# Two-half PSUM buffering of the gMLP spatial product between the tensor and vector engines

A Trainium2 kernel in raw Bass, reviewed for correctness before it was run.

## The reference

~~~python
import jax
import jax.numpy as jnp
from jax import lax
import numpy as np
D_MODEL = 1024
BATCH = 1
SEQ = 128
DEPTH = 2
DEC_BATCH = 1
DEC_SEQ = 1024
PAST_LEN = 128
GRID_W = 64
HEAD_DIM = 64
ATT_HEADS = 8
ATT_KV_HEADS = 2
ATT_GROUP = ATT_HEADS // ATT_KV_HEADS
ATT_WIDTH = ATT_HEADS * HEAD_DIM
KV_WIDTH = ATT_KV_HEADS * HEAD_DIM
M_HEADS = 4
M_DIM = 64
M_WIDTH = M_HEADS * M_DIM
G_GROUPS = 4
G_WIDTH = D_MODEL - ATT_WIDTH - M_WIDTH
CHUNK = 128
Q_BLOCK = 128
D_FF = 4 * D_MODEL
ROPE_BASE = 10000.0
EPS = 1e-6
DEEPNORM_ALPHA = (2 * DEPTH) ** 0.25
DEEPNORM_BETA = (8 * DEPTH) ** -0.25
PROJ_SIZES = (ATT_WIDTH, KV_WIDTH, KV_WIDTH, M_WIDTH, M_WIDTH, M_WIDTH, M_WIDTH, 4 * M_HEADS, G_WIDTH, G_WIDTH)
PROJ_WIDTH = ATT_WIDTH + 2 * KV_WIDTH + 4 * M_WIDTH + 4 * M_HEADS + 2 * G_WIDTH
kernel_name = "hybrid_diffusion_prefix_step"
def layer_norm(x, g, b):
    xf = x.astype(jnp.float32)
    mu = jnp.mean(xf, axis=-1, keepdims=True)
    var = jnp.mean(jnp.square(xf - mu), axis=-1, keepdims=True)
    y = (xf - mu) * lax.rsqrt(var + EPS) * g.astype(jnp.float32) + b.astype(jnp.float32)
    return y.astype(x.dtype)
def rms_norm(x, g):
    xf = x.astype(jnp.float32)
    y = xf * lax.rsqrt(jnp.mean(jnp.square(xf), axis=-1, keepdims=True) + EPS) * g.astype(jnp.float32)
    return y.astype(x.dtype)
def rope_1d(x, ang):
    cos = jnp.cos(ang)[None, :, None, :]
    sin = jnp.sin(ang)[None, :, None, :]
    xa, xb = jnp.split(x.astype(jnp.float32), 2, axis=-1)
    return jnp.concatenate([xa * cos - xb * sin, xa * sin + xb * cos], axis=-1).astype(x.dtype)
def axial_rope(x, rows):
    r, cidx = jnp.meshgrid(jnp.arange(rows, dtype=jnp.float32), jnp.arange(GRID_W, dtype=jnp.float32), indexing='ij')
    n_freq = HEAD_DIM // 4
    inv = ROPE_BASE ** (-jnp.arange(n_freq, dtype=jnp.float32) / n_freq)
    ang_r = r.reshape(-1)[:, None] * inv[None, :]
    ang_c = cidx.reshape(-1)[:, None] * inv[None, :]
    half = HEAD_DIM // 2
    return jnp.concatenate([rope_1d(x[..., :half], ang_r), rope_1d(x[..., half:], ang_c)], axis=-1)
def blocked_attention(q, k, v):
    B, T = q.shape[0], q.shape[1]
    nb = T // Q_BLOCK
    qb = q.reshape(B, nb, Q_BLOCK, ATT_KV_HEADS, ATT_GROUP, HEAD_DIM).transpose(1, 0, 2, 3, 4, 5)
    scale = HEAD_DIM ** -0.5
    def one_block(qblk):
        s = jnp.einsum('bqkgd,bskd->bkgqs', qblk, k).astype(jnp.float32) * scale
        p = jax.nn.softmax(s, axis=-1).astype(v.dtype)
        return jnp.einsum('bkgqs,bskd->bqkgd', p, v)
    o = lax.map(one_block, qb)
    return o.transpose(1, 0, 2, 3, 4, 5).reshape(B, T, ATT_WIDTH)
def mlstm_scan(q, k, v, ig, lf, state):
    B, T, H, D = q.shape
    nc = T // CHUNK
    to_c = lambda a: a.reshape(B, nc, CHUNK, H, D).transpose(1, 0, 3, 2, 4)
    to_cg = lambda a: a.reshape(B, nc, CHUNK, H).transpose(1, 0, 3, 2)
    mask = jnp.tril(jnp.ones((CHUNK, CHUNK), dtype=bool))
    def step(carry, inp):
        C, n, m = carry
        qc, kc, vc, ic, fc = inp
        b = jnp.cumsum(fc, axis=-1)
        logw = jnp.where(mask, b[..., :, None] - b[..., None, :] + ic[..., None, :], -jnp.inf)
        m_t = jnp.maximum(b + m[..., None], jnp.max(logw, axis=-1))
        w = jnp.exp(logw - m_t[..., None])
        s = jnp.einsum('bhtd,bhsd->bhts', qc, kc) * w
        inter = jnp.exp(b + m[..., None] - m_t)
        num = jnp.einsum('bhts,bhse->bhte', s, vc) + inter[..., None] * jnp.einsum('bhtd,bhde->bhte', qc, C)
        den = jnp.sum(s, axis=-1) + inter * jnp.einsum('bhtd,bhd->bht', qc, n)
        h = num / jnp.maximum(jnp.abs(den), jnp.exp(-m_t))[..., None]
        m_new = m_t[..., -1]
        decay = jnp.exp(b[..., -1] + m - m_new)
        wk = jnp.exp(b[..., -1:] - b + ic - m_new[..., None])
        C_new = decay[..., None, None] * C + jnp.einsum('bhs,bhsd,bhse->bhde', wk, kc, vc)
        n_new = decay[..., None] * n + jnp.einsum('bhs,bhsd->bhd', wk, kc)
        return (C_new, n_new, m_new), h
    state = tuple(s.astype(jnp.float32) for s in state)
    final, hs = lax.scan(step, state, (to_c(q), to_c(k), to_c(v), to_cg(ig), to_cg(lf)))
    return hs.transpose(1, 0, 3, 2, 4).reshape(B, T, H, D), final
def mlstm_bidir(q, k, v, o_pre, gates, state_f, state_b):
    B, T = q.shape[0], q.shape[1]
    flip = lambda a: jnp.flip(a, axis=1)
    h_f, st_f = mlstm_scan(q, k, v, gates[:, :, 0], jax.nn.log_sigmoid(gates[:, :, 1]), state_f)
    h_b, st_b = mlstm_scan(flip(q), flip(k), flip(v), flip(gates[:, :, 2]),
                           flip(jax.nn.log_sigmoid(gates[:, :, 3])), state_b)
    h = (h_f + flip(h_b)).reshape(B, T, M_WIDTH)
    return jax.nn.sigmoid(o_pre.astype(jnp.float32)) * h, st_f, st_b
def gmlp_spatial(u, v, ln_g, ln_b, ws, bs):
    B, T, _ = v.shape
    vn = layer_norm(v, ln_g, ln_b)
    vr = vn.reshape(B, T // CHUNK, CHUNK, G_GROUPS, G_WIDTH // G_GROUPS)
    s = jnp.einsum('gts,bcsgd->bctgd', ws, vr) + bs.T[None, None, :, :, None]
    return u * s.reshape(B, T, G_WIDTH)
def modulation(cv, w_mod, b_mod):
    return (jax.nn.silu(cv) @ w_mod + b_mod)[:, None, :]
def trunk_layer(x, mod, p, ctx=None):
    (w_in, q_g, k_g, gate_b, gln_g, gln_b, g_ws, g_bs, w_out, ln1_g, ln1_b, w_ff1, w_ff2, ln2_g, ln2_b) = p
    sh1, sc1, g1, sh2, sc2, g2 = jnp.split(mod, 6, axis=-1)
    B, T, _ = x.shape
    h = x * (1 + sc1) + sh1
    z = h @ w_in
    splits = np.cumsum(PROJ_SIZES)[:-1].tolist()
    qa, ka, va, qm, km, vm, om, gm, ug, vg = jnp.split(z, splits, axis=-1)
    qa = rms_norm(qa.reshape(B, T, ATT_HEADS, HEAD_DIM), q_g)
    ka = rms_norm(ka.reshape(B, T, ATT_KV_HEADS, HEAD_DIM), k_g)
    va = va.reshape(B, T, ATT_KV_HEADS, HEAD_DIM)
    qm = qm.reshape(B, T, M_HEADS, M_DIM).astype(jnp.float32)
    km = km.reshape(B, T, M_HEADS, M_DIM).astype(jnp.float32) * (M_DIM ** -0.5)
    vm = vm.reshape(B, T, M_HEADS, M_DIM).astype(jnp.float32)
    gates = gm.reshape(B, T, 4, M_HEADS).astype(jnp.float32) + gate_b.astype(jnp.float32)
    if ctx is None:
        q_att, k_all, v_all = qa, ka, va
        zero = (jnp.zeros((B, M_HEADS, M_DIM, M_DIM), jnp.float32),
                jnp.zeros((B, M_HEADS, M_DIM), jnp.float32),
                jnp.zeros((B, M_HEADS), jnp.float32))
        st_f, st_b = zero, zero
    else:
        k_c, v_c, st_f, st_b = ctx
        rows = T // GRID_W
        q_att = axial_rope(qa, rows)
        k_all = jnp.concatenate([k_c.astype(x.dtype), axial_rope(ka, rows)], axis=1)
        v_all = jnp.concatenate([v_c.astype(x.dtype), va], axis=1)
    att = blocked_attention(q_att, k_all, v_all)
    m_out, st_f_new, st_b_new = mlstm_bidir(qm, km, vm, om, gates, st_f, st_b)
    g_out = gmlp_spatial(ug, vg, gln_g, gln_b, g_ws, g_bs)
    y = jnp.concatenate([att, m_out.astype(x.dtype), g_out], axis=-1) @ w_out
    x = layer_norm(DEEPNORM_ALPHA * x + g1 * y, ln1_g, ln1_b)
    h2 = x * (1 + sc2) + sh2
    f = jnp.square(jax.nn.relu(h2 @ w_ff1)) @ w_ff2
    x = layer_norm(DEEPNORM_ALPHA * x + g2 * f, ln2_g, ln2_b)
    if ctx is None:
        return x, (ka, va, st_f_new, st_b_new)
    return x, None
def setup_inputs(seed: int = 0) -> dict:
    key = jax.random.key(seed)
    ks = jax.random.split(key, 32)
    nrm = lambda k, shape, s: jax.random.normal(k, shape, jnp.float32) * s
    D = D_MODEL
    gate_off = jnp.array([0.0, 3.0, 0.0, 3.0], jnp.float32)[None, :, None]
    return {
        "x_prompt": nrm(ks[0], (BATCH, SEQ, D), 1.0),
        "x_sample": nrm(ks[1], (DEC_BATCH, DEC_SEQ, D), 1.0),
        "c": nrm(ks[2], (DEC_BATCH, D), 1.0),
        "cache_attn_k": nrm(ks[3], (DEC_BATCH, DEPTH, PAST_LEN, ATT_KV_HEADS, HEAD_DIM), 1.0),
        "cache_attn_v": nrm(ks[4], (DEC_BATCH, DEPTH, PAST_LEN, ATT_KV_HEADS, HEAD_DIM), 1.0),
        "state_mlstm_C": nrm(ks[5], (DEC_BATCH, DEPTH, 2, M_HEADS, M_DIM, M_DIM), 0.1),
        "state_mlstm_n": nrm(ks[6], (DEC_BATCH, DEPTH, 2, M_HEADS, M_DIM), 0.1),
        "state_mlstm_m": nrm(ks[7], (DEC_BATCH, DEPTH, 2, M_HEADS), 0.5),
        "c_ctx": nrm(ks[8], (D,), 1.0),
        "w_mod": nrm(ks[9], (DEPTH, D, 6 * D), 0.5 * D ** -0.5),
        "b_mod": nrm(ks[10], (DEPTH, 6 * D), 0.1),
        "w_in": nrm(ks[11], (DEPTH, D, PROJ_WIDTH), D ** -0.5),
        "q_norm_g": 1.0 + nrm(ks[12], (DEPTH, HEAD_DIM), 0.1),
        "k_norm_g": 1.0 + nrm(ks[13], (DEPTH, HEAD_DIM), 0.1),
        "mlstm_gate_b": gate_off + nrm(ks[14], (DEPTH, 4, M_HEADS), 0.3),
        "gmlp_ln_g": 1.0 + nrm(ks[15], (DEPTH, G_WIDTH), 0.1),
        "gmlp_ln_b": nrm(ks[16], (DEPTH, G_WIDTH), 0.02),
        "gmlp_ws": nrm(ks[17], (DEPTH, G_GROUPS, CHUNK, CHUNK), CHUNK ** -0.5),
        "gmlp_bs": 1.0 + nrm(ks[18], (DEPTH, G_GROUPS, CHUNK), 0.1),
        "w_out": nrm(ks[19], (DEPTH, D, D), DEEPNORM_BETA * D ** -0.5),
        "ln1_g": 1.0 + nrm(ks[20], (DEPTH, D), 0.1),
        "ln1_b": nrm(ks[21], (DEPTH, D), 0.02),
        "w_ff1": nrm(ks[22], (DEPTH, D, D_FF), D ** -0.5),
        "w_ff2": nrm(ks[23], (DEPTH, D_FF, D), DEEPNORM_BETA * D_FF ** -0.5),
        "ln2_g": 1.0 + nrm(ks[24], (DEPTH, D), 0.1),
        "ln2_b": nrm(ks[25], (DEPTH, D), 0.02),
    }
def reference(x_prompt, x_sample, c, cache_attn_k, cache_attn_v, state_mlstm_C, state_mlstm_n, state_mlstm_m,
              c_ctx, w_mod, b_mod, w_in, q_norm_g, k_norm_g, mlstm_gate_b, gmlp_ln_g, gmlp_ln_b, gmlp_ws, gmlp_bs,
              w_out, ln1_g, ln1_b, w_ff1, w_ff2, ln2_g, ln2_b):
    xp, xs = x_prompt, x_sample
    ks_, vs_, Cs_, ns_, ms_ = [], [], [], [], []
    for l in range(DEPTH):
        p = (w_in[l], q_norm_g[l], k_norm_g[l], mlstm_gate_b[l], gmlp_ln_g[l], gmlp_ln_b[l], gmlp_ws[l],
             gmlp_bs[l], w_out[l], ln1_g[l], ln1_b[l], w_ff1[l], w_ff2[l], ln2_g[l], ln2_b[l])
        mod_ctx = modulation(c_ctx[None, :], w_mod[l], b_mod[l])
        xp, (k_l, v_l, sf, sb) = trunk_layer(xp, mod_ctx, p)
        ks_.append(k_l)
        vs_.append(v_l)
        Cs_.append(jnp.stack([sf[0], sb[0]], axis=1))
        ns_.append(jnp.stack([sf[1], sb[1]], axis=1))
        ms_.append(jnp.stack([sf[2], sb[2]], axis=1))
        mod_lat = modulation(c, w_mod[l], b_mod[l])
        ctx = (cache_attn_k[:, l], cache_attn_v[:, l],
               (state_mlstm_C[:, l, 0], state_mlstm_n[:, l, 0], state_mlstm_m[:, l, 0]),
               (state_mlstm_C[:, l, 1], state_mlstm_n[:, l, 1], state_mlstm_m[:, l, 1]))
        xs, _ = trunk_layer(xs, mod_lat, p, ctx)
    new_attn_k = jnp.stack(ks_, axis=1)
    new_attn_v = jnp.stack(vs_, axis=1)
    new_mlstm_C = jnp.stack(Cs_, axis=1)
    new_mlstm_n = jnp.stack(ns_, axis=1)
    new_mlstm_m = jnp.stack(ms_, axis=1)
    return (xp, xs, new_attn_k, new_attn_v, new_mlstm_C, new_mlstm_n, new_mlstm_m)
_drawn_inputs = setup_inputs
def setup_inputs(seed=0):
    import zlib
    import numpy as np
    out = dict(_drawn_inputs(seed))
    spreads = {}
    factors = {'cache_attn_k': 8.0,
     'cache_attn_v': 8.0,
     'state_mlstm_C': 8.0,
     'state_mlstm_n': 8.0,
     'state_mlstm_m': 8.0,
     'q_norm_g': 8.0,
     'gmlp_ln_g': 3.964,
     'gmlp_ln_b': 8.0,
     'gmlp_bs': 4.636}
    for name, (base, spread) in spreads.items():
        noise = np.random.default_rng([zlib.crc32(name.encode()), seed]).standard_normal(out[name].shape)
        drawn = base * np.exp(spread * noise) if base else spread * noise
        out[name] = jnp.asarray(drawn.astype(out[name].dtype))
    for name, factor in factors.items():
        out[name] = (out[name] * factor).astype(out[name].dtype)
    return out
~~~

## The kernel before

This version passed the check below.

Parts that the change does not touch are left out, as marked.

~~~python
from contextlib import ExitStack
import numpy as np
import concourse.bass as bass
from concourse import mybir
ALU = mybir.AluOpType
ACT = mybir.ActivationFunctionType
AX = mybir.AxisListType
F32 = mybir.dt.float32
F32R = mybir.dt.float32r
P = 128
D = 1024
KT = D // P
SEQ = 128
DEC_SEQ = 1024
NS = DEC_SEQ // P
NT = NS + 1
TOK = NT * P
GRP = 3 * P
NL = 2
HD = 64
HQ, HKV = 8, 2
HG = HQ // HKV
MH = 4
FF = 4 * D
HC = 4 * P
NFF = FF // HC
W = 512
EPS = 1e-6
M_SCALE = HD ** -0.5
ALPHA = (2 * NL) ** 0.25
NEG = -1e30
ZQM, ZKM, ZVM, ZOM, ZUG = 0, 256, 512, 768, 1024
ZW = 1280
ZQ, ZK, ZV = 0, 0, 128
SLOTS = 8
G_IN, G_OUT, G_FF = 5, 2, 2 * NFF
GROUPS = G_IN + G_OUT + G_FF
RAW = 4
ROWS = 36
VE = HD + 1
PV = 2 * VE
NG = 2 * NT
N_E = 2 * (NS * NT + 1)
SCORES_AT = {1: 1, 3: 2, 6: 3}
PREP = ((0, 1), (), (2,), ())
PASSES = 6
FREED = (1, 1, 2, 2, 6, 6, 6, 5, 5)
N_P = 2 * NS * PASSES + 2
N_A = 2 * NS * 3
START = 8
NSLOT = 11
NCH = 4
CHUNKS = NL * 3 * NCH
HALVES = ((0, 1, 2, 3), (6, 7, 8, 9), (4, 5, 10, 11))
Z_CHUNKS = {0: (0, 1, 2), 1: (3, 4), 2: (5, 6, 7)}
M_ROWS = 3 * NCH
TURNED_CHUNKS = range(G_IN + G_OUT + 2, G_IN + G_OUT + 2 + 3 * NCH, 2)
FF_CHUNKS = 2
# ... lines 59 to 75 left out
RING = ring_order()
AT = {e: i for i, e in enumerate(RING)}
C_ID, C_MF, C_MB, C_BM, C_SEL, C_SELP = 0, 128, 256, 384, 514, 514 + 8
NCONST = C_SELP + 4 * 128
# ... lines 80 to 89 left out
FIRST_ORDER = ((0, 0), (1, 0), (0, 1), (1, 1), (0, 2), (1, 2)) + tuple((m, g) for m in (2, 3) for g in range(3))
# ... lines 91 to 125 left out
def build(nc, x_in, cond, w_mod, m_slots, b_mod, b_cols, w_slots, consts, rope, cache_k, cache_v, state0, row_in,
          qk_g, gln, ws_t, bs_t, ln_gb, ln_cols, y_out, k_out, v_out, c_out, n_out, m_out):
    zq_dram = nc.dram_tensor("zq_dram", (NT, P, W), F32, kind="Internal").ap()
    zk_dram = nc.dram_tensor("zk_dram", (NT, P, 2 * P), F32, kind="Internal").ap()
    sc_dram = nc.dram_tensor("sc_dram", (D * 2,), F32, kind="Internal").ap()
    gate_dram = nc.dram_tensor("gate_dram", (NL, 2, 2, 2, W), F32, kind="Internal").ap()
    with ExitStack() as ctx:
# ... lines 133 to 208 left out
        hh = put("hh", [2, MH, HD])
        stg = put("stg", [2, W])
        selc = put("selc", [2 * MH])
        selr = put("selr", [2 * MH], F32R)
        mrow = put("mrow", [5, NT], rows=ROWS)
        dec = put("dec", [8, 2, 2])
        den = put("den", [2, 2, MH])
        wst = put("wst", [4, P])
        glnb = put("glnb", [2, 256])
        bst = put("bst", [4])
# ... lines 219 to 287 left out
        ps = ctx.enter_context(nc.psum_tensor("ps", [P, 8, 512], F32))
        def sem(name):
            return ctx.enter_context(nc.semaphore(name))
        names = """passed const_ld mk_done mod_b_ld mod_b0_ld mod_st mod_ready silu_e mod_ps mod_row mod_tp mod_col phase_end
# ... lines 292 to 295 left out
            u_v u_kw u_ps u_done m_st m_tp m_qk m_D m_S m_w m_sw m_num m_og m_fin st_out
            sp_out0 sp_out1 kva_ld kvb_ld zq_ld zq_rest gm_ld gm_vn gm_ps gm_done k_ones
            at_ld v_st m_read kd_done kd_ps k_hi k_lo kv_out
            qd_done q_ps q_hi_done q_lo_done s_ps mx_done dg_done st_ps ex_done sum_done pv_done mb_ps mb_done
# ... lines 300 to 302 left out
        S = dict((n, sem(n)) for n in names)
# ... lines 304 to 307 left out
        X_BANKS = ((3, 4), (5, 7))
        N_BANKS = ((0, 1), (2, 6))
        T_BANKS = ((4, 5), (6, 7))
        G_BANK, FIRST_BANK = (2, 5), (0, 3)
# ... lines 312 to 437 left out
        def _(pool):
# ... lines 439 to 470 left out
            for L in range(NL):
# ... lines 472 to 483 left out
                pool.dma_start(selp[:], consts[:, C_SELP:C_SELP + 4 * P].rearrange("p (a b) -> p a b", b=P)).then_inc(S["ml_ld"], 16)
                pool.dma_start(wst[:], ws_t[L]).then_inc(S["gm_ld"], 16)
                pool.dma_start(bst[:], bs_t[L]).then_inc(S["gm_ld"], 16)
                pool.dma_start(glnb[:], gln[L]).then_inc(S["gm_ld"], 16)
# ... lines 488 to 510 left out
                for t in range(NT):
                    pool.wait_ge(S["kv_in"], NT * L + t + 1)
                    power(ss[:, t, HQ:HQ + HKV + 1]).then_inc(S["kv_rs"], 1)
                    pool.wait_ge(S["gm_vn"], NT * L + t + 1)
                    spill(t, stg[:, t % 2, 0:2 * P], zk_dram[t])
                    if t == 3:
                        pool.wait_ge(S["cs_ready"], L + 1)
# ... lines 518 to 521 left out
                    if t == NS:
                        pool.dma_start(k_out[L], stg[:, t % 2, 0:P]).then_inc(S["kv_out"], 16)
                        pool.dma_start(v_out[L], stg[:, t % 2, P:2 * P]).then_inc(S["kv_out"], 16)
                for t in range(NT):
                    pool.wait_ge(S["z_done"], START + 45 * L + 36 + t + 1)
                    if t == 1:
                        pool.wait_ge(S["sp_out0"], 16 * (NT * L + 5))
                        pool.wait_ge(S["sp_out1"], 16 * (NT * L + 4))
                    spill(NT + t, stg[:, (NT + t) % 2], zq_dram[t])
                    pool.wait_ge(S["q_in"], NT * L + t + 1)
                    power(ss[:, t, 0:HQ]).then_inc(S["q_rs"], 1)
# ... lines 533 to 573 left out
                def step(t, g, nk, pk, nn, prep):
                    G, E, B, A = counts(L, t, g)
# ... lines 576 to 641 left out
        def _(act):
# ... lines 643 to 687 left out
            def turned_m(L, n):
                N = NT * L + n
# ... lines 690 to 696 left out
            def weights(L, n, d):
                N = NT * L + n
# ... lines 699 to 710 left out
            for L in range(NL):
# ... lines 712 to 782 left out
                for s_ in range(2 * NT):
# ... lines 784 to 794 left out
                    bank = 1 if s_ < NT or not t else t % 2
                    z_tile(L, 3 + s_ // NT, t, stg[:, s_ % 2], ps[:, bank, :])
                    weights(L, s_ // 2, s_ % 2)
                def values_in():
# ... lines 799 to 829 left out
                def step(t, g, nk, pk, nn, prep):
                    G, E, B, A = counts(L, t, g)
# ... lines 832 to 924 left out
        def _(dve):
# ... lines 926 to 1000 left out
            for L in range(NL):
# ... lines 1002 to 1041 left out
                N = DEC_SEQ
# ... lines 1043 to 1111 left out
                        states(n, n + 1, 8 - n)
                hf_ = hh[:].rearrange("p a b c -> p (a b c)")
                def keys_in(t):
                    st = stg[:, t % 2]
                    dve.wait_ge(S["z_done"], START + 45 * L + 27 + t + 1)
                    dve.bn_stats(st6[:, t, 0], st[:, 2 * P:W])
                    dve.tensor_tensor(hf_[:, 0:P], st[:, 0:P], st[:, 0:P], ALU.mult)
                    dve.drain()
                    dve.bn_aggr(mv[:, t], st6[:, t, 0])
                    dve.tensor_reduce(ss[:, t, HQ:HQ + HKV], hf_[:, 0:P].rearrange("p (a b) -> p a b", b=HD), AX.X, ALU.add)
                    dve.drain()
                    k2 = ss[:, t, HQ:HQ + HKV]
                    dve.tensor_scalar(k2, k2, 1.0 / HD, EPS, ALU.mult, ALU.add)
                    dve.tensor_scalar(ss[:, t, 10:11], mv[:, t, 1:2], EPS, None, ALU.add).then_inc(S["kv_in"], 1)
                def keys_normed(t):
                    k, v = stg[:, t % 2, 0:P].rearrange("p (a b) -> p a b", b=HD), stg[:, t % 2, 2 * P:W]
                    if t == 0:
                        dve.wait_ge(S["gm_ld"], 64 * L + 64)
                    dve.wait_ge(S["kv_rs"], NT * L + t + 1)
                    dve.scalar_tensor_tensor(v, v, mv[:, t, 0:1], glnb[:, 0], ALU.subtract, ALU.mult)
                    dve.tensor_tensor(k, k, b2(ss[:, t, HQ:HQ + HKV], HD), ALU.mult)
                    dve.drain()
                    dve.scalar_tensor_tensor(v, v, ss[:, t, 10:11], glnb[:, 1], ALU.mult, ALU.add)
                    dve.tensor_tensor(k, k, spread(gk[:], HKV), ALU.mult).then_inc(S["gm_vn"], 1)
                states(NS, 10, 10)
                keys_in(0)
                dve.wait_ge(S["cs_ld"], 16 * L + 16)
                dve.wait_ge(S["ml_zero"], 3 * L + 3)
                dve.drain()
                tmp = hn[:].rearrange("p a b c -> p (a b c)")[:, 0:4 * VE].rearrange("p (a b) -> p a b", b=VE)
                flat = lambda ap: ap.rearrange("p a b c -> p (a b) c")
                for i in range(NS):
                    if i == 2:
                        keys_normed(0)
                    dve.tensor_tensor(tmp, flat(cs[:, i]), b2(dec[:, i].rearrange("p a b -> p (a b)"), VE), ALU.mult)
                    dve.drain()
                    ins = dve.tensor_tensor(flat(cs[:, i + 1]), flat(cs[:, i + 1]), tmp, ALU.add)
                    dve.drain()
                ins.then_inc(S["cs_ready"], 1)
                def keys_turned(t0, t1):
                    m_ = t1 - t0
                    k = z[:, t0:t1, 0:P].rearrange("p a (b c) -> p a b c", c=HD)
                    for v in range(HKV):
                        for r in range(2):
                            h_ = slice(r * HD // 2, (r + 1) * HD // 2)
                            k4, d4, s4 = (ap[:, :, h_].rearrange("p a (b c) -> p a b c", b=2)
                                          for ap in (k[:, :, v], ktmp[:, 0:m_, v], z[:, t0:t1, W + HD:W + 2 * HD]))
                            dve.tensor_tensor(d4, k4[:, :, ::-1, :], s4, ALU.mult)
                    dve.drain()
                    dve.tensor_tensor(k, k, z[:, t0:t1, W:W + HD].unsqueeze(2).broadcast_to([P, m_, HKV, HD]), ALU.mult)
                    dve.drain()
                    dve.tensor_tensor(k, k, ktmp[:, 0:m_], ALU.add).then_inc(S["kd_done"], 1)
                    dve.drain()
                def weighted(n):
                    N = NT * L + n
                    wt_ = wts[n % 2]
                    dve.wait_ge(S["m_S"], START + N + 1)
                    dve.wait_ge(S["m_w"], START + 2 * N + 2)
                    for d in range(2):
                        ins = dve.tensor_tensor(wt_[:, d].rearrange("p a b -> p (a b)"), ps[:, 2, :],
                                                wt_[:, d].rearrange("p a b -> p (a b)"), ALU.mult)
                    ins.then_inc(S["m_sw"], 1)
                def output_gate(n):
                    og_ = ogs[n % 2]
                    dve.wait_ge(S["m_og"], NT * L + n + 1)
                    dve.tensor_scalar(og_[:], og_[:], 1.0, None, ALU.add)
                    dve.drain()
                    dve.reciprocal(og_[:], og_[:])
                def numbers_read(n):
                    N = NT * L + n
                    dve.wait_ge(S["m_num"], START + N + 1)
                    v = lambda b: ps[:, b, 0:2 * PV].rearrange("p (a b) -> p a b", b=VE)
                    pairs = ps[:, 6:8, 0:2 * PV].rearrange("p e (d a b) -> p d a e b", d=2, b=VE)
                    for d in range(2):
                        dve.tensor_tensor(hn[:, d].rearrange("p (a e) b -> p a e b", e=2), pairs[:, d],
                                          b2(cols[:, n, 2, d].rearrange("p (a e) -> p a e", e=2), VE), ALU.mult)
                    dve.drain()
                    for d in range(2):
                        ins = dve.tensor_tensor(hn[:, d], hn[:, d], v(4 + d), ALU.add)
                    return ins
                def outputs_m(n):
                    if n < NS:
                        numbers_read(n)
                    dve.drain()
                    dve.scalar_tensor_tensor(den[:, 0], hn[:, :, :, HD], -1.0, hn[:, :, :, HD], ALU.mult, ALU.max)
                    dve.drain()
                    dve.tensor_tensor(den[:, 0], den[:, 0], cols[:, n, 3], ALU.max)
                    dve.drain()
                    dve.reciprocal(den[:, 1], den[:, 0])
                    dve.drain()
                    for d in range(2):
                        dve.tensor_tensor(hh[:, d], hn[:, d, :, 0:HD], b2(den[:, 1, d], HD), ALU.mult)
                    dve.drain()
                    dve.tensor_tensor(hh[:, 0], hh[:, 0], hh[:, 1], ALU.add)
                    dve.drain()
                    dve.tensor_tensor(z[:, n, ZOM:ZOM + 256], hh[:, 0].rearrange("p a b -> p (a b)"), ogs[n % 2][:],
                                      ALU.mult).then_inc(S["m_fin"], 1)
                def gated(t):
                    ug, gs = z[:, t, ZUG:ZUG + 256], hf_[:, 256:512]
                    dve.wait_ge(S["gm_ps"], NT * L + t + 1)
                    dve.tensor_tensor(gs.rearrange("p (a b) -> p a b", b=HD), ps[:, 0, 0:256].rearrange("p (a b) -> p a b", b=HD),
                                      b2(bst[:], HD), ALU.add)
                    dve.drain()
                    dve.tensor_tensor(ug, ug, gs, ALU.mult).then_inc(S["gm_done"], 1)
                    dve.drain()
                def queries_in(t):
                    st = stg[:, (NT + t) % 2]
                    dve.wait_ge(S["z_done"], START + 45 * L + 36 + t + 1)
                    dve.tensor_tensor(hf_, st, st, ALU.mult)
                    dve.drain()
                    dve.tensor_reduce(ss[:, t, 0:HQ], hf_.rearrange("p (a b) -> p a b", b=HD), AX.X, ALU.add)
                    dve.drain()
                    q8 = ss[:, t, 0:HQ]
                    dve.tensor_scalar(q8, q8, 1.0 / HD, EPS, ALU.mult, ALU.add).then_inc(S["q_in"], 1)
                for s_ in range(2 * NT):
                    n = s_ // 2
                    if s_ == NT - 1:
                        split_lo(dve, L, 4, range(RAW, SLOTS))
                    if 0 < s_ < NT:
                        keys_in(s_)
                    elif s_:
                        queries_in(s_ - NT)
                    if s_ == 0:
                        weighted(0)
                    if s_ % 2 == 0 and n:
                        outputs_m(n - 1)
                    dve.drain()
                    if s_ == 14:
                        dve.wait_ge(S["kva_ld"], 48 * (L + 1))
                        keys_turned(0, 5)
                    if s_ == 16:
                        dve.wait_ge(S["kvb_ld"], 32 * (L + 1))
                        keys_turned(5, NS)
                    if 0 < s_ < NT:
                        keys_normed(s_)
                    if 0 < s_ <= NT:
                        gated(s_ - 1)
                    if s_ % 2:
                        if n:
                            weighted(n)
                        if s_ == NT - 2:
                            split_lo(dve, L, 4, range(RAW))
                        if n < NS:
                            output_gate(n)
                def normed(t, nh, c0, k0, which, extra):
                    o_ = qn[:, 0:nh * HD].rearrange("p (a b) -> p a b", b=HD)
                    dve.tensor_tensor(o_, zq[:, t, c0:c0 + nh * HD].rearrange("p (a b) -> p a b", b=HD),
                                      b2(ss[:, t, k0:k0 + nh], HD), ALU.mult)
                    dve.drain()
                    dve.scalar_tensor_tensor(o_, o_, extra, spread(gq[:, which], nh), ALU.mult, ALU.mult)
                    dve.drain()
                def rotated(t, nh, a):
                    o_ = qn[:, 0:nh * HD].rearrange("p (a b) -> p a b", b=HD)
                    dve.tensor_tensor(qd[:, a:a + nh, 0], o_, spread(rope_of(t, 0), nh), ALU.mult)
                    for r in range(2):
                        h_ = HD // 2
                        q4 = o_[:, :, r * h_:(r + 1) * h_].rearrange("p a (b c) -> p a b c", b=2)
                        d4 = qd[:, a:a + nh, 1, r * h_:(r + 1) * h_].rearrange("p a (b c) -> p a b c", b=2)
                        s4 = rope_of(t, 1)[:, r * h_:(r + 1) * h_].rearrange("p (b c) -> p b c", b=2)
                        dve.tensor_tensor(d4, q4[:, :, ::-1, :], spread(s4, nh), ALU.mult)
                def doubled(nh, a):
                    dve.drain()
                    dve.tensor_tensor(qd[:, a:a + nh, 0], qd[:, a:a + nh, 0], qd[:, a:a + nh, 1], ALU.add)
                    dve.drain()
                    return dve.tensor_copy(qd[:, a:a + nh, 1], qd[:, a:a + nh, 0])
                def keys_lo(n):
                    c = slice(n * P, (n + 1) * P)
                    dve.wait_ge(S["k_hi"], 10 * L + n + 1)
                    low_rows = slice(0, HD) if key_rows(n).start else slice(HD, P)
                    dve.tensor_tensor(kst[low_rows, :, c], ps[0:HD, n % 4, 0:2 * P].rearrange("p (a b) -> p a b", b=P),
                                      kst2[0:HD, :, c].bitcast(F32), ALU.subtract).then_inc(S["k_lo"], 1)
                for n in range(2):
                    keys_lo(n)
                dve.wait_ge(S["at_ld"], 48 * L + 48)
                def queries(t, g, parts=range(3)):
                    o = g * HG
                    sample = not (isinstance(t, int) and t == NS)
                    if 0 in parts:
                        normed(t, HG, ZQ + o * HD, o, 0, HD ** -0.5)
                    if 1 in parts and sample:
                        rotated(t, HG, o)
                    if 2 in parts and sample:
                        doubled(HG, o).then_inc(S["qd_done"], 1)
                    elif 2 in parts:
                        dve.tensor_copy(qd[:, o:o + HG], qn[:, 0:HG * HD].rearrange("p (a b) -> p a b", b=HD).unsqueeze(2)
                                        .broadcast_to([P, HG, 2, HD])).then_inc(S["qd_done"], 1)
                def queries_lo(G, g):
                    dve.wait_ge(S["q_hi_done"], G + 1)
                    dve.tensor_tensor(q_lo[0:HD, g], ps[0:HD, 7, :].rearrange("p (a b) -> p a b", b=P),
                                      q_hi[0:HD, g].bitcast(F32), ALU.subtract).then_inc(S["q_lo_done"], 1)
                def maximum(G, g, h, nk, bank=0):
                    dve.wait_ge(S["s_ps"], START + HG * G + h + 1)
                    i_ = ps[:, bank:bank + 3, :].rearrange("p a b -> p (a b)")[:, 0:NT * P].unsqueeze(1) if nk == NT else ps[:, 0:1, 0:P]
                    dve.tensor_reduce(nm[:, g, h:h + 1], i_, AX.XY, ALU.max, negate=True).then_inc(S["mx_done"], 1)
                def maxima(G, g):
                    dve.wait_ge(S["s_ps"], START + HG * (G + 1))
                    dve.tensor_reduce(nm[:, g], ps[:, 0, :].rearrange("p (a b) -> p a b", b=P), AX.X, ALU.max,
                                      negate=True).then_inc(S["mx_done"], HG)
                def outputs(t, g, G):
                    dve.wait_ge(S["ot_ps"], START + G + 1)
                    o4 = ps[:, 7, :].rearrange("p (a b) -> p a b", b=P)
# ... lines 1313 to 1332 left out
                def step(t, g, nk, pk, nn, prep):
                    G, E, B, A = counts(L, t, g)
# ... lines 1335 to 1557 left out
        def _(pe):
# ... lines 1559 to 1599 left out
                    if wait_w:
                        pe.wait_ge(S["w_lo_done"], slot(L, g, k) + 1)
                    mm = product(out, hi[:, k, a], lo[:, k, a], w_hi[:, k, 0:cols_], w_lo[:, k, 0:cols_],
                                 k == 0, k == KT - 1, S["w_used"] if last_tile and k else None)
                mm.then_inc(done, 1)
            for L in range(NL):
                def first_turned(t):
                    if t % 3 == 0:
                        pe.wait_ge(x_ld[t // 3], 16)
                    if t == 1:
                        pe.wait_ge(S["mod_col"], NCH)
                    if t > 1:
                        pe.wait_ge(S["hi_done"], t - 1)
                    for k in range(KT):
                        mm = pe.transpose(ps[:, T_BANKS[t % 2][k // 4], (k % 4) * P:(k % 4 + 1) * P], acc[:, t, k * P:(k + 1) * P], ident[:])
                    mm.then_inc(S["xT_ps"], 1)
                def gates_row(t):
                    pe.wait_ge(S["gt_done"], NT * L + t + 1)
                    if t % 3 == 0 and t:
                        pe.wait_ge(S["gr_done"], 3 * L + t // 3)
                    pe.transpose(ps[:, G_BANK[L], t % 3 * P:(t % 3 + 1) * P], gt[:, t % 3], ident[:]).then_inc(S["gt_tp"], 1)
                if not L:
                    for t in range(2):
                        first_turned(t)
                else:
                    pe.wait_ge(S["f_acc"], START + 18 * NFF * L)
                def first_modulation(t):
                    i, at = t // 2, t % 2 * 4
                    if i and not at:
                        pe.wait_ge(S["mod_col"], NCH + i)
                    if i < 3:
                        mod_slots(NCH + i, range(at, at + 4), 3)
                def modulation(c, t):
                    here = Z_CHUNKS.get(c, ()) if L == 0 else ()
                    if not here or t == 0 or c == 0:
                        return
                    n, w_ = (2, 4) if len(here) == 3 else (3, 3)
                    i, at = (t - 1) // n, (t - 1) % n * w_
                    if i < len(here):
                        mod_slots(NCH + here[i], range(at, min(at + w_, KT)), 3)
                    if 0 < i <= len(here) and at == 0 and kind_of(NCH + here[i - 1]) < 2:
                        mod_turn(NCH + here[i - 1], 2)
                def rows_T():
                    pe.wait_ge(S["act_row"], 2 * L + 2)
                    own(pe)
                    for t in range(NT):
                        for q, r in enumerate((ri, rf, r_r, r_d)):
                            o = (t % 3) * 4 * ROWS + q * ROWS
                            pe.transpose(ps[:, 4 + t // 3, o:o + ROWS], r[:, t * P:(t + 1) * P], ident[0:ROWS, 0:ROWS])
                    pe.wait_ge(S["ml_ld"], 32 * L + 32)
                    for j in range(4):
                        mm = pe.matmul(ps[:, 7, j * NT:(j + 1) * NT], selp[0:ROWS, j], mrow[:, 4], start=True, stop=True)
                    mm.then_inc(S["rt_ps"], 1)
                def states(n):
                    pe.wait_ge(S["u_v"], NT * L + n + 1)
                    pe.wait_ge(S["u_kw"], NT * L + n + 1)
                    pe.wait_ge(S["u_done"], START + NT * L + n - 1)
                    if n == 0:
                        pe.wait_ge(S["row_free"], L + 1)
                    for d in range(2):
                        for p_ in range(2):
                            mm = pe.matmul(ps[:, 4 + 2 * (n % 2) + d, p_ * PV:(p_ + 1) * PV], kws[n % 2][:, d, p_ * P:(p_ + 1) * P],
                                           vexts[n % 2][:, 2 * p_:2 * p_ + 2, :].rearrange("p a b -> p (a b)"), start=True, stop=True)
                    mm.then_inc(S["u_ps"], 1)
                def turned_m(n):
                    pe.wait_ge(S["m_sw"], START + NT * L + n)
                    for p_ in range(2):
                        pe.transpose(ps[:, 2, p_ * P:(p_ + 1) * P], z[:, n, ZQM + p_ * P:ZQM + (p_ + 1) * P], ident[:])
                        mm = pe.transpose(ps[:, 2, (2 + p_) * P:(3 + p_) * P], z[:, n, ZKM + p_ * P:ZKM + (p_ + 1) * P], ident[:])
                    mm.then_inc(S["m_tp"], 1)
                def decay_m(n, d):
                    pe.wait_ge(S["m_w"], START + 2 * (NT * L + n) + d)
                    pe.matmul(ps[:, 3, :], idr[:], mkr[:, d].unsqueeze(1).broadcast_to([P, MH, P]), start=True, stop=False)
                    for h in range(MH):
                        mm = pe.matmul(ps[:, 3, h * P:(h + 1) * P], selr[0:64 + ROWS, d * MH + h:d * MH + h + 1].broadcast_to([64 + ROWS, P]),
                                       rneg[:, n * P:(n + 1) * P],
                                       start=False, stop=(h == MH - 1))
                    mm.then_inc(S["m_D"], 1)
                def scores_m(n):
                    pe.wait_ge(S["m_qk"], START + NT * L + n + 1)
                    for p_ in range(2):
                        mm = pe.matmul(ps[:, 2, p_ * 256:(p_ + 1) * 256], kT[:, p_],
                                       qbd[:, p_].rearrange("p a b -> p (a b)"), start=True, stop=True)
                    mm.then_inc(S["m_S"], 1)
                def numerators_m(n):
                    pe.wait_ge(S["m_fin"], START + NT * L + n)
                    pe.wait_ge(S["cs_ready"], L + 1)
                    for d, s_ in enumerate((n, NS - 1 - n) if n < NS else (NT, NT)):
                        for p_ in range(2):
                            for e in range(2):
                                a, o = slice(HD * e, HD * e + HD), (2 * d + p_) * VE
                                pe.matmul(ps[:, 6 + e, o:o + VE], qbd[a, p_, e], cs[a, s_, d, p_], start=True, stop=True)
                    pe.wait_ge(S["m_sw"], START + NT * L + n + 1)
                    pe.wait_ge(S["m_st"], NT * L + n + 1)
                    for d in range(2):
                        for h in range(MH):
                            mm = pe.matmul(ps[:, 4 + d, h * VE:(h + 1) * VE], wts[n % 2][:, d, h], vexts[n % 2][:, h], start=True, stop=True)
                    mm.then_inc(S["m_num"], 1)
                def gmlp(t):
                    pe.wait_ge(S["gm_vn"], NT * L + t + 1)
                    pe.wait_ge(S["gm_done"], NT * L + t)
                    for g in range(4):
                        mm = pe.matmul(ps[:, 0, g * HD:(g + 1) * HD], wst[:, g], stg[:, t % 2, 2 * P + g * HD:2 * P + (g + 1) * HD],
                                       start=True, stop=True)
                    mm.then_inc(S["gm_ps"], 1)
                for c in range(G_IN):
                    for t in range(NT):
                        x = 9 * c + t
                        s_ = x - 27
                        bank = x % 2 if s_ < 0 else 1 if s_ < NT or not t else t % 2
                        if not (L or c) and t + 2 < NT:
                            first_turned(t + 2)
                        if not c:
                            bank = FIRST_BANK[L] + t % 2
                            pe.wait_ge(S["h_done"], START + 2 * NT * L + t + 1)
                        pe.wait_ge(S["z_done"], START + 45 * L + x - (1 if s_ < 1 or s_ > NT + 2 else 0))
                        if s_ == NT + 2:
                            pe.wait_ge(S["gm_done"], NT * (L + 1))
                        dense(L, c, t, bank, W if c else 256 + 4 * MH, t == 0, t == NT - 1, S["z_ps"])
                        if 1 <= x <= NT:
                            gates_row(x - 1)
                        if not (L or c):
                            if t in (2, 4, 6):
                                mod_turn(NCH + t // 2 - 1, 3, GRP)
                            if t < 6:
                                first_modulation(t)
                        modulation(c, t)
                        if c == 1 and t == 6:
                            rows_T()
                        if c == 2 and t:
                            states(t - 1)
                        if s_ == 0:
                            states(NS)
                        if s_ >= 2 and s_ % 2 == 0:
                            numerators_m(s_ // 2 - 1)
                        if s_ >= 0 and s_ % 2 == 0:
                            turned_m(s_ // 2)
                        if s_ > 0 and s_ % 2:
                            scores_m(s_ // 2)
                        if 1 <= s_ <= NT:
                            gmlp(s_ - 1)
                        if s_ >= 0:
                            decay_m(s_ // 2, s_ % 2)
                def keys_T(n):
                    src = keys_of(n) if n < NS else kvt[:, 0] if n == NS else keys_of(NS)
                    if n == NS:
                        pe.wait_ge(S["at_ld"], 48 * L + 48)
                    pe.wait_ge(S["k_lo"], START + 10 * L + n - 3)
                    for v in range(HKV):
                        mm = pe.transpose(ps[0:HD, n % 4, v * P:(v + 1) * P], src[:, v * HD:(v + 1) * HD], ident[:])
                    mm.then_inc(S["kd_ps"], 1)
                pe.wait_ge(S["kd_done"], 2 * (L + 1))
                pe.wait_ge(S["z_done"], START + 45 * (L + 1))
                own(pe)
                for n in range(2):
                    keys_T(n)
                numerators_m(NS)
                def busy(n, bank):
                    for _ in range(n):
                        pe.matmul(ps[HD:P, bank, 256:256 + P], ident[:, 0:HD], ident[:], start=True, stop=True)
                for n in range(2, 6):
                    keys_T(n)
                def queries_T(G, g):
                    pe.wait_ge(S["qd_done"], G + 1)
                    pe.wait_ge(S["oy_done"], START + G - 2)
                    for h in range(HG):
                        mm = pe.transpose(ps[:, 7, h * P:(h + 1) * P], qd[:, g * HG + h].rearrange("p a b -> p (a b)"), ident[:])
                    mm.then_inc(S["q_ps"], 1)
                def scores(G, g, h, nk, pk, bank=0):
                    pe.wait_ge(S["mx_done"], START + HG * G + h - (1 if bank or not pk and G % NG == 0 else 0))
                    if h == 0:
                        pe.wait_ge(S["q_hi_done"], G + 1)
                    tiles = kst[:, g, 0:NS * P].rearrange("p (a b c) -> p a b c", b=2, c=P)
                    for b in range(2):
                        a = key_rows(b)
                        pe.matmul(ps[:, bank + b, :], q_hi[a, g, h], tiles[a, :, b], start=True, stop=True)
                    a = key_rows(NS)
                    pe.matmul(ps[:, bank + 2, 0:P], q_hi[a, g, h], kst[a, g, NS * P:NT * P], start=True, stop=True).then_inc(S["s_ps"], 1)
                def scores_last(G, g):
                    pe.wait_ge(S["mx_done"], START + HG * G)
                    pe.wait_ge(S["q_hi_done"], G + 1)
                    for h in range(HG):
                        mm = pe.matmul(ps[:, 0, h * P:(h + 1) * P], q_hi[:, g, h], kst[:, g, NT * P:(NT + 1) * P], start=True, stop=True)
                    mm.then_inc(S["s_ps"], HG)
                def scores_T(G, E, g, j, nk, pk):
                    if j == 0:
                        pe.wait_ge(S["q_lo_done"], START + G + 1)
                        pe.wait_ge(S["mb_done"], G + 1)
                    pe.wait_ge(S["ex_done"], START + E + j - 1)
                    k2 = slice((j if nk == NT else NT) * P, (j + 1 if nk == NT else NT + 1) * P)
                    out = ps[:, 3 + (j + g) % 2, :]
                    pe.matmul(out, kst[:, g, k2], q_hi[:, g].rearrange("p a b -> p (a b)"), start=True, stop=False)
                    pe.matmul(out, kst2[:, g, k2], q_lo[:, g].rearrange("p a b -> p (a b)"), start=False, stop=True).then_inc(S["st_ps"], 1)
                def shift(G, g):
                    pe.wait_ge(S["dg_done"], HG * G + HG)
                    pe.matmul(ps[:, 0, :], one_r[:], dg[:, g].rearrange("p a b -> p (a b)"), start=True, stop=True).then_inc(S["mb_ps"], 1)
                def side(j, w, bank, weights, moving, start, stop):
                    return pe.matmul(ps[j:j + w, bank, :], weights, moving, start=start, stop=stop)
                def pairs(G, E, g, i):
                    if i == 0:
                        pe.wait_ge(S["o_cp"], START + G)
                    pe.wait_ge(S["ex_done"], START + E + 2 * i + 2)
                    side(0, HD, 5, vst[:, g, 2 * i], pr[:, 2 * i], i == 0, False)
# ... lines 1803 to 1834 left out
                def step(t, g, nk, pk, nn, prep):
                    G, E, B, A = counts(L, t, g)
# ... lines 1837 to 1973 left out
_INS = ["x_in", "cond", "w_mod", "m_slots", "b_mod", "b_cols", "w_slots", "consts", "rope", "cache_k", "cache_v", "state0", "row_in",
        "qk_g", "gln", "ws_t", "bs_t", "ln_gb", "ln_cols"]
_OUTS = [(NT, P, D), (NL, P, P), (NL, P, P), (NL, 2, MH, HD, HD), (NL, 2, MH, HD, 1), (NL, 2, MH, 1)]
# ... lines 1977 to 2041 left out
def program(nc, arrays):
    args = [nc.dram_tensor(f"in_{n}", v.shape, F32, kind="ExternalInput").ap() for n, v in arrays.items()]
    args += [nc.dram_tensor(f"out_{i}", s, F32, kind="ExternalOutput").ap() for i, s in enumerate(_OUTS)]
# ... lines 2045 to 2057 left out
~~~

## The change

The spatial gMLP product of each token tile goes to PSUM bank 0, where the vector engine adds the bias and gates with it. Only half of the bank was in use, so each product had to wait until the previous tile had been gated. The change puts even tiles in columns 0:256 and odd tiles in 256:512, and relaxes the `gm_done` wait by one tile. The tensor engine may then compute tile t while the vector engine is still consuming tile t-1.

~~~diff
--- before.py
+++ after.py
@@ -1208,9 +1208,10 @@
                                       ALU.mult).then_inc(S["m_fin"], 1)
                 def gated(t):
                     ug, gs = z[:, t, ZUG:ZUG + 256], hf_[:, 256:512]
                     dve.wait_ge(S["gm_ps"], NT * L + t + 1)
-                    dve.tensor_tensor(gs.rearrange("p (a b) -> p a b", b=HD), ps[:, 0, 0:256].rearrange("p (a b) -> p a b", b=HD),
+                    o = t % 2 * 256
+                    dve.tensor_tensor(gs.rearrange("p (a b) -> p a b", b=HD), ps[:, 0, o:o + 256].rearrange("p (a b) -> p a b", b=HD),
                                       b2(bst[:], HD), ALU.add)
                     dve.drain()
                     dve.tensor_tensor(ug, ug, gs, ALU.mult).then_inc(S["gm_done"], 1)
                     dve.drain()
@@ -1696,11 +1697,13 @@
                             mm = pe.matmul(ps[:, 4 + d, h * VE:(h + 1) * VE], wts[n % 2][:, d, h], vexts[n % 2][:, h], start=True, stop=True)
                     mm.then_inc(S["m_num"], 1)
                 def gmlp(t):
                     pe.wait_ge(S["gm_vn"], NT * L + t + 1)
-                    pe.wait_ge(S["gm_done"], NT * L + t)
+                    if t > 1:
+                        pe.wait_ge(S["gm_done"], NT * L + t - 1)
+                    o = t % 2 * 256
                     for g in range(4):
-                        mm = pe.matmul(ps[:, 0, g * HD:(g + 1) * HD], wst[:, g], stg[:, t % 2, 2 * P + g * HD:2 * P + (g + 1) * HD],
+                        mm = pe.matmul(ps[:, 0, o + g * HD:o + (g + 1) * HD], wst[:, g], stg[:, t % 2, 2 * P + g * HD:2 * P + (g + 1) * HD],
                                        start=True, stop=True)
                     mm.then_inc(S["gm_ps"], 1)
                 for c in range(G_IN):
                     for t in range(NT):
~~~

## The check

The check is the build for the chip, then a run in the instruction-level simulator with its race detector on. The run must end, and the outputs must be finite and agree with the reference within bounds. The ways it can end:

A. it passes
B. a data race: two accesses to the same memory (SBUF, PSUM or DRAM) that nothing orders, a PSUM bank conflict among them
C. a semaphore race: a wait that different increments can meet, or an increment or clear that is not ordered with a wait and can change what the wait sees
D. deadlock or hang: instructions wait on each other for ever, whether the build finds the cycle, the simulator stops, or the run times out
E. NaN or inf turns up in an output or on the way
F. wrong values: finite, but they differ from the reference by more than the check allows
G. a read of memory that was never written or still holds another tile's data, or an access out of bounds
H. the build refuses the kernel: no space, an operand or instruction that the hardware rules do not allow, or a check of the builder such as low-precision accumulation
I. the chip stops the program with an error

## The review, before the run

**PSUM bank 0, PE against DVE (highest risk).** `gmlp(t)` writes `ps[:, 0, o + g * HD:...]`, and `gated(t)` reads `ps[:, 0, o:o + 256]`. Both cover all 128 partitions. The halves share no bytes, but 512 fp32 columns are one 2 KiB bank. The Trainium skill's "PSUM — Partial Sum Buffer" says a TensorE write and a VectorE read of one bank and quadrant collide even at disjoint columns. So `gmlp(t)` must still be ordered against `gated(t-1)`.

The old wait, `gm_done >= NT * L + t`, gave that order. The new one, `NT * L + t - 1`, proves only that `gated(t-2)` is done. The remaining wait is `gm_vn >= NT * L + t + 1`, raised by `keys_normed(t)`. On DVE trip s_ = t, the code runs `keys_normed(s_)` and then `gated(s_ - 1)`. The signal that releases `gmlp(t)` therefore comes just before the read of `gated(t-1)`.

Worked case, L = 0, t = 2:
- DVE trip 2 raises `gm_vn` to 3, then `gated(1)` reads columns 256:512.
- PE trip s_ = 3 runs `gmlp(2)`, which needs `gm_vn >= 3` and `gm_done >= 1`. The latter was met by `gated(0)`. It writes columns 0:256.

Other waits that could order the pair:
- `z_done >= START + 30` proves that ACT has stored tile 2. `keys_in(2)` waits for that same tile, so this comes before `gated(1)`.
- `scores_m(1)` waits on `m_qk`, which follows from PE's own transposes through ACT. No visible line ties it to `gated(1)`. The ACT lines for this loop are partly omitted.
- `m_sw`, waited on at PE trip 2, reaches `weighted(0)`, which DVE ran on trip 0.
- `m_fin` comes from `outputs_m`, which precedes `keys_normed` within a DVE trip.

Odd t from 3 is safe. For t = 3, `numerators_m(1)` on PE trip 4 waits for `weighted(1)`, which follows `gated(2)` on DVE trip 3. For t = 1 this does not help, because `weighted(0)` is moved up to trip 0. The unordered pairs are thus t = 1, 2, 4, 6 and 8, in both layers.

The rest of the visible code keeps to bank discipline. `gates_row` fills three column blocks and waits on `gr_done` before reuse. `dense` stays on bank 1 while gMLP owns bank 0. `busy` uses partitions HD:P, clear of the key transposes in 0:HD.

**Same-half reuse.** `gmlp(t)` and `gmlp(t-2)` share columns, and `gm_done >= NT * L + t - 1` means `gated(t-2)` has finished. Safe.

**Tiles 0 and 1 without a wait.** In layer 1 the previous layer's reads are covered by `gm_done >= NT * (L + 1)` at s_ == NT + 2. The earlier dense tile x = 26 in bank 0 is drained before s_ = 1, through `z_done`. Safe.

**Bank 0 back to `dense`.** The first use is at s_ = NT + 2, behind all nine gated tiles. Safe.

**Semaphore counts.** `gm_ps`, `gm_vn` and `gm_done` each still rise once per tile, nine per layer. One engine raises each, in order. A lower threshold cannot add a deadlock.

**`stg[:, t % 2]`.** The weights, the moving operand and `gm_vn` are unchanged. `gmlp(t)` still follows the DVE normalisation of that slot.

**Indices and bounds.** The largest column is 256 + 256 = 512, the end of the bank. Reader and writer compute the same `o`.

**Written bits and values.** Every matmul is a single `start=True, stop=True` group, so a cleared bit in the other half loses no sum. The old code already issued four such groups in one bank before a read. The arithmetic is unchanged.

**Least trust.** The wait `NT * L + t - 1` in `gmlp`: it treats half a bank as an independent buffer. A pass would need a detector that compares bytes only, or an order in the omitted ACT lines.

A 14%, B 80%, C 1%, D 1%, E 0.5%, F 1.5%, G 0.5%, H 0.5%, I 1%.
Forecast: B.

## The result

The version failed with a data race.

~~~text
PsumBankConflict: PSUM bank conflict (core 0): PE WRITE(ps) and the earlier DVE READ(ps) both use PSUM bank 0, partitions 0-31, and nothing orders them: the earlier instruction is DVE instruction #296 and engine PE is only synchronized with DVE instructions through #295. Two engines may not access one 2048-byte PSUM bank within the same 32-partition quadrant at the same time, reads included and whether or not their bytes overlap (here partitions 0-127 on DVE and 0-127 on PE): the bank is one single-ported RAM per partition and the hardware does not arbitrate. On trn2 the NEFF runs to completion and NRT reports TRAINIUM_NC_ERROR_TYPE_PSUM_COLLISION (NRT_EXEC_COMPLETED_WITH_ERR, code 1004), a colliding read can return corrupted data and a colliding Activation or DVE write is mostly dropped; measured for every pairing of a PE write, an Activation read or write and a DVE read or write in one block, clean across quadrants and across banks. Order the two with a semaphore wait, or put them on different banks. (neuron-cc's scheduler fences such pairs, in a pass concourse does not run; Tile serializes the accesses to each PSUM bank.)
Prior Instruction I-6720 : DVE TensorTensor wait:S[gm_ps]>=1 out=[dt.float32@hh_96_set+256:[[512, 128], [1, 256]]] in=[dt.float32@ps_set:[[4096, 128], [1, 256]], dt.float32@bst_105_set:[[4, 128], [1, 4], [0, 64]]] op=AluOpType.add 
Current Instruction I-14020 :  PE Matmult wait:S[gm_vn]>=2 out=[dt.float32@ps_set+256:[[4096, 128], [1, 64]]] in=[dt.float32@stg_97_set+768:[[1024, 128], [1, 64]], dt.float32@wst_103_set:[[512, 128], [1, 128]]] start_tensor_calc=True stop_tensor_calc=True tile_size=(128, 128) tile_position=(0, 0) 
~~~

## The repair

A later version passed the same check. Against the failing version:

~~~diff
--- before.py
+++ after.py
@@ -1203,20 +1203,19 @@
                         dve.tensor_tensor(hh[:, d], hn[:, d, :, 0:HD], b2(den[:, 1, d], HD), ALU.mult)
                     dve.drain()
                     dve.tensor_tensor(hh[:, 0], hh[:, 0], hh[:, 1], ALU.add)
                     dve.drain()
                     dve.tensor_tensor(z[:, n, ZOM:ZOM + 256], hh[:, 0].rearrange("p a b -> p (a b)"), ogs[n % 2][:],
                                       ALU.mult).then_inc(S["m_fin"], 1)
                 def gated(t):
                     ug, gs = z[:, t, ZUG:ZUG + 256], hf_[:, 256:512]
                     dve.wait_ge(S["gm_ps"], NT * L + t + 1)
-                    o = t % 2 * 256
-                    dve.tensor_tensor(gs.rearrange("p (a b) -> p a b", b=HD), ps[:, 0, o:o + 256].rearrange("p (a b) -> p a b", b=HD),
+                    dve.tensor_tensor(gs.rearrange("p (a b) -> p a b", b=HD), ps[:, 0, 0:256].rearrange("p (a b) -> p a b", b=HD),
                                       b2(bst[:], HD), ALU.add)
                     dve.drain()
                     dve.tensor_tensor(ug, ug, gs, ALU.mult).then_inc(S["gm_done"], 1)
                     dve.drain()
                 def queries_in(t):
                     st = stg[:, (NT + t) % 2]
                     dve.wait_ge(S["z_done"], START + 45 * L + 36 + t + 1)
                     dve.tensor_tensor(hf_, st, st, ALU.mult)
                     dve.drain()
@@ -1226,33 +1225,33 @@
                     dve.tensor_scalar(q8, q8, 1.0 / HD, EPS, ALU.mult, ALU.add).then_inc(S["q_in"], 1)
                 for s_ in range(2 * NT):
                     n = s_ // 2
                     if s_ == NT - 1:
                         split_lo(dve, L, 4, range(RAW, SLOTS))
                     if 0 < s_ < NT:
                         keys_in(s_)
                     elif s_:
                         queries_in(s_ - NT)
+                    if 0 < s_ <= NT:
+                        gated(s_ - 1)
                     if s_ == 0:
                         weighted(0)
                     if s_ % 2 == 0 and n:
                         outputs_m(n - 1)
                     dve.drain()
                     if s_ == 14:
                         dve.wait_ge(S["kva_ld"], 48 * (L + 1))
                         keys_turned(0, 5)
                     if s_ == 16:
                         dve.wait_ge(S["kvb_ld"], 32 * (L + 1))
                         keys_turned(5, NS)
                     if 0 < s_ < NT:
                         keys_normed(s_)
-                    if 0 < s_ <= NT:
-                        gated(s_ - 1)
                     if s_ % 2:
                         if n:
                             weighted(n)
                         if s_ == NT - 2:
                             split_lo(dve, L, 4, range(RAW))
                         if n < NS:
                             output_gate(n)
                 def normed(t, nh, c0, k0, which, extra):
                     o_ = qn[:, 0:nh * HD].rearrange("p (a b) -> p a b", b=HD)
@@ -1692,23 +1691,21 @@
                                 pe.matmul(ps[:, 6 + e, o:o + VE], qbd[a, p_, e], cs[a, s_, d, p_], start=True, stop=True)
                     pe.wait_ge(S["m_sw"], START + NT * L + n + 1)
                     pe.wait_ge(S["m_st"], NT * L + n + 1)
                     for d in range(2):
                         for h in range(MH):
                             mm = pe.matmul(ps[:, 4 + d, h * VE:(h + 1) * VE], wts[n % 2][:, d, h], vexts[n % 2][:, h], start=True, stop=True)
                     mm.then_inc(S["m_num"], 1)
                 def gmlp(t):
                     pe.wait_ge(S["gm_vn"], NT * L + t + 1)
-                    if t > 1:
-                        pe.wait_ge(S["gm_done"], NT * L + t - 1)
-                    o = t % 2 * 256
+                    pe.wait_ge(S["gm_done"], NT * L + t)
                     for g in range(4):
-                        mm = pe.matmul(ps[:, 0, o + g * HD:o + (g + 1) * HD], wst[:, g], stg[:, t % 2, 2 * P + g * HD:2 * P + (g + 1) * HD],
+                        mm = pe.matmul(ps[:, 0, g * HD:(g + 1) * HD], wst[:, g], stg[:, t % 2, 2 * P + g * HD:2 * P + (g + 1) * HD],
                                        start=True, stop=True)
                     mm.then_inc(S["gm_ps"], 1)
                 for c in range(G_IN):
                     for t in range(NT):
                         x = 9 * c + t
                         s_ = x - 27
                         bank = x % 2 if s_ < 0 else 1 if s_ < NT or not t else t % 2
                         if not (L or c) and t + 2 < NT:
                             first_turned(t + 2)
~~~

## Which parts matter

Each of these was run through the same check:

- only the part of the repair at lines 1248 to 1249 (from `if 0 < s_ <= NT:`) of the failing version: deadlocked ("DeadlockException: Deadlock detected! / simulate(): machine quiescent with 48 timeline(s) still parked — deadlock: /   core 0 I-1320: parked on SemWait { wait: SyncWait { sync_type: semaphore, id: 130, ant_name: Some("kv_in"), wait_mode: sem_ge_imm, wait_value: Some(5), wait_reg: None }, receive_overhead_ns: 35 }")
- only the part of the repair at lines 1701 to 1705 (from `if t > 1:`) of the failing version: gave wrong values ("output 0 (1, 128, 1024): relative error 2.868e-06 (under 2e-2 is asked for); farthest at (0, 52, 710): 1.549367904663086 for 1.5494587421417236 / output 1 (1, 1024, 1024): relative error 3.322e-01 (under 2e-2 is asked for); farthest at (0, 410, 827): 2.3320767879486084 for -3.442840576171875 / output 2 (1, 2, 128, 2, 64): relative error 1.297e-06 (under 2e-2 is asked for); farthest at (0, 1, 92, 1, 58): 0.5779913067817688 for 0.5780243873596191")
- the repair without its part at lines 1212 to 1213 (from `o = t % 2 * 256`) of the failing version: gave wrong values ("output 0 (1, 128, 1024): relative error 2.868e-06 (under 2e-2 is asked for); farthest at (0, 52, 710): 1.549367904663086 for 1.5494587421417236 / output 1 (1, 1024, 1024): relative error 3.322e-01 (under 2e-2 is asked for); farthest at (0, 410, 827): 2.3320767879486084 for -3.442840576171875 / output 2 (1, 2, 128, 2, 64): relative error 1.297e-06 (under 2e-2 is asked for); farthest at (0, 1, 92, 1, 58): 0.5779913067817688 for 0.5780243873596191")
- the repair without its part at lines 1235 to 1235 (from `if s_ == 0:`) of the failing version: deadlocked ("DeadlockException: Deadlock detected! / simulate(): machine quiescent with 47 timeline(s) still parked — deadlock: /   core 0 I-1309: parked on SemWait { wait: SyncWait { sync_type: semaphore, id: 130, ant_name: Some("kv_in"), wait_mode: sem_ge_imm, wait_value: Some(4), wait_reg: None }, receive_overhead_ns: 35 }")
- the repair without its part at lines 1701 to 1705 (from `if t > 1:`) of the failing version: gave wrong values ("output 0 (1, 128, 1024): relative error 2.868e-06 (under 2e-2 is asked for); farthest at (0, 52, 710): 1.549367904663086 for 1.5494587421417236 / output 1 (1, 1024, 1024): relative error 3.870e-01 (under 2e-2 is asked for); farthest at (0, 664, 477): 2.4314064979553223 for -4.498901844024658 / output 2 (1, 2, 128, 2, 64): relative error 1.297e-06 (under 2e-2 is asked for); farthest at (0, 1, 92, 1, 58): 0.5779913067817688 for 0.5780243873596191")
- only the part of the repair at lines 1212 to 1213 (from `o = t % 2 * 256`) of the failing version: failed with a data race, as before

## Why

**The fault.** The change moved odd tiles to columns 256:512 of `ps[:, 0, ...]` and relaxed the order. `gmlp` no longer waits for `gm_done >= NT * L + t`. It now has `if t > 1:` and `NT * L + t - 1`. Both halves lie in the same 2 KiB bank on all 128 partitions, so separate columns do not replace the lost wait.

**The reported pair.** The DVE instruction waits for `gm_ps` of 1. With `NT * L + t + 1` this is `gated(0)` in layer 0, reading columns 0:256. The PE instruction waits for `gm_vn` of 2 and writes from `ps_set+256`. It is the first matmul of `gmlp(1)`.

On DVE trip s_ = 1 the order is `keys_in(1)`, `keys_normed(1)`, `gated(0)`. The last operation of `keys_normed(1)` raises `gm_vn` to 2, and the bank read comes next. On PE trip s_ = 2, `gmlp(1)` needs only that `gm_vn`, and at t = 1 it has no `gm_done` wait at all. Of the other DVE signals that the visible code has PE wait for there, the latest, `m_sw` in `numerators_m(0)`, reaches back to `weighted(0)` on DVE trip 0. This fits the message: PE is synchronized through #295, and the read is #296.

**What removes it.** Two parts of the repair each restore a real order.
- **Lines 1701 to 1705** bring back `pe.wait_ge(S["gm_done"], NT * L + t)`. `gm_done` rises after the bank read and a drain, so `gmlp(t)` follows `gated(t-1)`. With only this part the race report is gone and the run ends with wrong values.
- **The move of `gated(s_ - 1)`** ahead of `keys_normed(s_)` makes `gm_vn` itself prove that the read is over. The repair without 1701 to 1705 keeps the relaxed wait and still shows no race, only wrong values.

Both are cures rather than a silenced check. Either is enough for the order. The version before the change passed with the old wait and the late call, so the move is not needed once the wait is back.

**The wrong values are a separate matter.** They come from a writer and reader that disagree on the half.
- With `gmlp` on 0:256 and `gated` still on `o`, odd tiles read 256:512, which `gmlp` never writes. This gives 3.322e-01 in two runs.
- With `gmlp` on halves and `gated` on 0:256, odd tiles find the previous even tile's product. This gives 3.870e-01.

Output 0 stays right because the prompt is tile NS = 8, an even tile. Lines 1212 to 1213 only keep the reader matched to the writer. Alone they leave the race in place.

**The deadlocks come from cutting the move in two.** In both runs `gated` is called nowhere, so `gm_done` never rises.
- **Only 1248 to 1249:** on PE trip 3, `dense` for x = 30 comes first, then `gmlp(2)` waits for `gm_done` of 1. `dense` for x = 31 stands behind it on trip 4. `keys_in(4)` needs that tile, so `kv_in` stays at 4 and Pool parks on 5.
- **Repair without 1235:** `gmlp(1)` on PE trip 2 is the waiter, `dense` for x = 30 stands behind it, `keys_in(3)` never gets its tile, and Pool parks on 4.

**Not settled.** The tool stopped at t = 1, so whether t = 2, 4, 6 and 8 race is not shown. Keeping the halves on both sides with the old wait should pass, and so should keeping them with the move. Both are not run, and neither would let the product overlap the previous tile's read.

## On a chip

It could do harm on a chip. The Trainium skill's "PSUM — Partial Sum Buffer" reports that a TensorE write and a VectorE read in one bank and quadrant, even at disjoint columns, raise a collision error (status 1004) and that most colliding reads return wrong data. Whether the two accesses would actually meet in time here depends on timing that no run shows.

## The review in hindsight

The forecast and the cause were right. The deciding step was to treat the two column ranges as one bank and then ask what the weaker wait still proves: "proves only that `gated(t-2)` is done". The review then placed the other signal, `gm_vn`, "just before the read of `gated(t-1)`", which is what the tool states with #295 and #296.

It also searched other waits on PE's path, and so separated odd t from 3, ordered through `weighted`, from t = 1, where `weighted(0)` runs on trip 0. The reported pair is t = 1, which is in its list.

One weakness is the choice of worked case. It counted out t = 2, which partly rests on "No visible line ties it". Tile t = 1 comes first, skips the `gm_done` wait entirely through `if t > 1:`, and would have been the simpler case, though waits whose producers are left out, such as `m_st`, stand before it too. No run shows whether t = 2 races.

## What to carry to other kernels

When a PSUM buffer is split to let one engine write while another reads, count banks and 32-partition quadrants, not columns: two halves of one bank still need the full order between the engines. When a wait is loosened by one trip, list what the remaining waits prove and find where each signal stands in the producer's program order. A signal raised just before the read does not cover the read; moving the read ahead of the signal did here, with a `dve.drain()` between the two. Change the writer's and the reader's offset together, since a mismatch here, once the order was restored, gave finite wrong values with no race report.
